# A change to a kernel

A Trainium2 kernel in raw Bass. Each change is traced through the code before it is run; then its result is given, and at the end why.

## The inputs

From the reference program:

~~~python
D_MODEL = 1024
BATCH = 1
SEQ = 512
DEPTH = 2
CHUNK = 64
N_MIXERS = 2
N_A = (DEPTH + 1) // 2
N_B = DEPTH // 2
N_HEADS_A = 16
HEAD_DIM_A = D_MODEL // N_HEADS_A
Q_BLOCK = 128
D_RNN = D_MODEL
N_BLOCKS_B = 8
BLOCK_B = D_RNN // N_BLOCKS_B
CONV_B = 4
LRU_C = 8.0
D_FF = 2816
CONV_F = 3
D_PLE = 256
LN_EPS = 1e-5
ALPHA = (2.0 * DEPTH) ** 0.25
BETA = (8.0 * DEPTH) ** -0.25
kernel_name = "fox_rglru_deepnorm_convffn_hybrid"
~~~

The reference program's inputs, by name, type and shape:

~~~text
x: float32 [1, 512, 1024]
p: float32 [2, 1, 512, 256]
a_w_in: float32 [1, 1024, 3088]
a_b_f: float32 [1, 16]
a_w_out: float32 [1, 1024, 1024]
b_w_in: float32 [1, 1024, 2048]
b_conv_w: float32 [1, 4, 1024]
b_conv_b: float32 [1, 1024]
b_w_a: float32 [1, 8, 128, 128]
b_b_a: float32 [1, 8, 128]
b_w_i: float32 [1, 8, 128, 128]
b_b_i: float32 [1, 8, 128]
b_lam: float32 [1, 1024]
b_w_out: float32 [1, 1024, 1024]
f_w_up: float32 [2, 1024, 5632]
f_conv_w: float32 [2, 3, 5632]
f_conv_b: float32 [2, 5632]
f_w_down: float32 [2, 2816, 1024]
ln1_g: float32 [2, 1024]
ln1_b: float32 [2, 1024]
ln2_g: float32 [2, 1024]
ln2_b: float32 [2, 1024]
ple_w: float32 [2, 256, 1024]
ple_gate_w: float32 [2, 1024, 1024]
ple_gate_b: float32 [2, 1024]
~~~

## The kernel

This version passes the check below. Parts that the changes do not touch are left out, as marked.

~~~python
from contextlib import ExitStack
import concourse.bass as bass
from concourse import mybir
F32 = mybir.dt.float32
F32R = mybir.dt.float32r
BF16 = mybir.dt.bfloat16
ALU = mybir.AluOpType
ACT = mybir.ActivationFunctionType
AX_X = mybir.AxisListType.X
P = 128
SEQ = 512
D_MODEL = 1024
DEPTH = 2
HEADS = 16
HEAD_DIM = D_MODEL // HEADS
D_FF = 2816
D_PLE = 256
CONV_F = 3
CONV_B = 4
LN_EPS = 1e-5
ALPHA = (2.0 * DEPTH) ** 0.25
KT = D_MODEL // P
FT = D_FF // P
PAIRS = HEADS // 2
QT = SEQ // P
UNIT = KT * P
TOGETHER = 5
OUT_TOGETHER = (5, 7)
SHIFT_TILES = 3
SLOTS = 4
TURN_AT = 2
FIRST_AT = (1, 1, 4, 5, 6)
SECOND_AT = (0, 0, 2, 3, 4)
PARTS_AT = 5
PLE_AT = (0, 1, 3)
MASKED = -3.0e38
LOG1P_TERMS = [1.0 / (2 * n + 1) for n in range(9)]
COLS = {}
def _columns():
    at = 0
    for layer in range(DEPTH):
        for name, n in (("ln1_g", KT), ("ln1_b", KT), ("ln2_g", KT), ("ln2_b", KT), ("gate_b", KT),
                        ("conv", 2 * FT * (CONV_F + 1))):
            COLS[name, layer] = at
            at += n
    for name, n in (("rg_conv", KT * (CONV_B + 1)), ("rg_ba", KT), ("rg_bi", KT), ("rg_lam", KT)):
        COLS[name] = at
        at += n
    return at
N_COLS = _columns()
class Phase:
    def __init__(self, slots, iters, widths, first, filled, lead):
        self.slots, self.iters, self.widths, self.first, self.filled, self.lead = (
            slots, iters, widths, first, filled, lead)
    def unit(self, i, r):
        return i * len(self.slots) + (self.first + r)
    def fills(self, i, r):
        s = self.slots[r]
        return i * self.slots.count(s) + (self.filled[s] + self.slots[:r + 1].count(s))
    def slot_free(self, i, r):
        return i * len(self.slots) + (self.first + r + 1 + SLOTS - self.lead[r])
    def done(self, i, r):
        return i * len(self.slots) + (self.first + r + 1 + SLOTS)
def plan():
    whole = [UNIT]
    down = [8 * P, 7 * P, 7 * P]
    want = [("qkv", [0, 1, 2], PAIRS, whole), ("out0", [0, 1, 2, 3], 2, whole),
            ("up0", [0, 1, 2, 3], 2 * FT // 4, whole), ("down0", [0, 1, 2] * 2, KT // 2, down),
# ... lines 69 to 75 left out
        before, at = list(filled), first
        for _ in range(iters):
# ... lines 78 to 85 left out
def hybrid_trunk_kernel(nc, xT, pT, w_square, w_down, w_forget, b_forget, w_lru, columns, outT):
    phases = plan()
    with ExitStack() as ctx:
        def sem(name):
            return ctx.enter_context(nc.semaphore(name))
        start = (nc.sbuf_base + 63) // 64 * 64
        size = 207 * 1024
        ctx.enter_context(nc.sbuf_tensor("arena", [P, size // 4], F32))
        at = [start]
        def place(name, shape, dt, where=None):
            n = 4 if dt != BF16 else 2
            for k in shape[1:]:
                n *= k
            n = (n + 63) // 64 * 64
            where = at if where is None else where
            t = nc.alloc_sbuf_tensor_at(name, shape, dt, offset=where[0])
            where[0] += n
            assert where[0] <= start + size, name
            return t
# ... lines 105 to 112 left out
        mean_of = place("mean_of", [P, P], F32)
# ... lines 114 to 118 left out
        less_shift = place("less_shift", [P, 1], F32)
# ... lines 120 to 122 left out
        squares = part_total
        shift = place("shift", [P, SEQ], F32)
        dist = place("dist", [P, 2, SEQ], F32)
        total = place("total", [P, SEQ], F32)
# ... lines 127 to 137 left out
        mix_hi = place("mix_hi", [P, KT, SEQ], F32R, a)
# ... lines 139 to 170 left out
        banks = [ctx.enter_context(nc.psum_tensor(f"bank{n}", [P, SEQ], F32)) for n in range(8)]
        c_dram = nc.dram_tensor("forget_rows", (HEADS, SEQ), F32, kind="Internal").ap()
# ... lines 173 to 188 left out
        part_sum, shift_done, shift_ready, parts_ready, sum_ready, mean_done, var_done, var_ready = (
            sem(n) for n in ("part_sum", "shift_done", "shift_ready", "parts_ready", "sum_ready", "mean_done",
                             "var_done", "var_ready"))
        dev_ready, diag_ready, spread_done, scaled = (
            sem(n) for n in ("dev_ready", "diag_ready", "spread_done", "scaled"))
# ... lines 194 to 206 left out
        def tail(widths, r):
            return sum(widths[:r % 3])
        def one(t, m):
            return t[:, m, :] if isinstance(m, int) else t[:, bass.ds(m, 1), :].rearrange("p a n -> p (a n)")
        def next_tiles(r):
            return ((), (0,), (1,), (2, 3))[r]
# ... lines 213 to 245 left out
        def _(pool):
# ... lines 247 to 264 left out
            for ph in phases.values():
                with pool.Fori(0, ph.iters) as i:
                    for r, s in enumerate(ph.slots):
# ... lines 268 to 274 left out
                        pool.tensor_tensor(w_lo[:, s, 0:w], stage[:, s, 0:w], w_hi[:, s, 0:w].bitcast(F32),
                                           ALU.subtract).then_inc(unit_split, 1)
        @block.tensor
        def _(pe):
            pe.sem_inc(unit_used, SLOTS)
            def unit_ready(ph, i, r):
                pe.wait_ge(unit_split, ph.done(i, r))
            def three(out, s, c, m_hi, m_lo, first, last):
                pe.matmul(out, w_hi[:, s, c:c + P], m_hi, start=first, stop=False)
                pe.matmul(out, w_hi[:, s, c:c + P], m_lo, start=False, stop=False)
                return pe.matmul(out, w_lo[:, s, c:c + P], m_hi, start=False, stop=last)
            def whole_tile(ph, i, r, bank, hi, lo, beside={}):
                unit_ready(ph, i, r)
                for k in range(KT):
                    if k - 1 in beside:
                        beside[k - 1]()
                    mm = three(banks[bank][:], ph.slots[r], k * P, hi[:, k, :], lo[:, k, :], k == 0, k == KT - 1)
                mm.then_inc(unit_used, 1)
            def norm_shift(n):
                pe.wait_ge(part_sum, n + 1)
                pe.matmul(banks[6][:], shift_of[:], part_total[:], start=True, stop=True).then_inc(shift_done, 1)
            def token_sums(c, src, weights, start, stop):
                for t in range(QT):
                    mm = pe.matmul(banks[6][:, c + t:c + t + 1], src[:, t * P:(t + 1) * P], weights,
                                   start=start and t == 0, stop=stop, skip_group_check=True)
                return mm
            def norm_parts(n):
                pe.wait_ge(parts_ready, n + 1)
                pe.matmul(banks[7][:], mean_of[:], total[:], start=True, stop=False)
                token_sums(0, shift, less_shift[:], True, False)
                token_sums(0, total, mean_of[:, 0:1], False, False)
                token_sums(QT, squares, mean_of[:, 0:1], False, False)
            def norm_mean(n):
                pe.wait_ge(sum_ready, n + 1)
                pe.matmul(banks[7][:], mean_of[:], x[:, KT - 1, :], start=False, stop=True).then_inc(mean_done, 1)
                token_sums(0, x[:, KT - 1, :], mean_of[:, 0:1], False, True)
            def norm_square(n):
                pe.wait_ge(square_done, (n + 1) * KT)
                token_sums(QT, dist[:, (KT - 1) % 2, :], mean_of[:, 0:1], False, True).then_inc(var_done, 1)
            def norm_spread(n):
                for t in range(QT):
                    pe.wait_ge(diag_ready, n * QT + t + 1)
                    mm = pe.matmul(banks[6][:, t * P:(t + 1) * P], mean_of[:], dist[:, 0, t * P:(t + 1) * P],
                                   start=True, stop=True, skip_group_check=True)
                mm.then_inc(spread_done, 1)
            pe.wait_ge(inputs_loaded, 64)
            pe.wait_ge(consts_set, 1)
            for k in range(KT):
                mm = pe.matmul(banks[0][0:HEADS, :], wf[:, k, :], x[:, k, :], start=(k == 0), stop=(k == KT - 1))
            mm.then_inc(fg_done, 1)
            qkv = phases["qkv"]
            S_AT = [(3, 384), (4, 0), (3, 0), (2, 0)]
            def project(j, r, bank, beside={}):
                whole_tile(qkv, j, r, bank, x_hi, x_lo, beside)
            def scores(j, h):
                pe.wait_ge(exp_ready, j * 8 + (h * 4))
                if h == 0:
                    pe.wait_ge(q_read, j + 1)
                    pe.wait_ge(kv_read, j * 2 + 2)
                    pe.wait_ge(row_loaded, j * 16 + 16)
                for t in (3, 2, 0, 1):
                    bank, c = S_AT[t]
                    w = (t + 1) * P
                    pe.matmul(banks[bank][:, c:c + w], q_ext[0:HEAD_DIM + 1, h, t * P:(t + 1) * P],
                              k_ext[0:HEAD_DIM + 1, h, 0:w], start=True, stop=False, skip_group_check=True)
                    mm = pe.matmul(banks[bank][:, c + w - P:c + w], ident_bf[:], mask_bf[:], start=False,
                                   stop=True, skip_group_check=True)
                mm.then_inc(s_done, 1)
            PT_AT = [(5, 0), (6, 0), (5, 0), (5, 256)]
            def turn_probs(j, h, step):
                if step == 0:
                    pe.wait_ge(probs_ready, j * 2 + (h + 1))
                pe.wait_ge(pt_read, j * 6 + (h * 3 + max(step, 1)))
                for kt in ((0,), (1,), (2, 3))[step]:
                    bank, c = PT_AT[kt]
                    for t in range(kt, QT):
                        a0 = (t * (t + 1) // 2 + kt) * P
                        mm = pe.transpose(banks[bank][:, c + (t - kt) * P:c + (t - kt + 1) * P],
                                          probs[:, h, a0:a0 + P], ident[:])
                mm.then_inc(pt_done, 1)
            def sum_values(j, h, tiles):
                if h == 0 and tiles[0] == 0:
                    pe.wait_ge(vt_read, j + 1)
                for kt in tiles:
                    w, c0 = (QT - kt) * P, sum(QT - t for t in range(kt)) * P
                    pe.wait_ge(pt_read, j * 6 + (h * 3 + min(kt, 2) + 2))
                    mm = pe.matmul(banks[7][h * HEAD_DIM:(h + 1) * HEAD_DIM, kt * P:SEQ],
                                   v_tok[:, kt, h * HEAD_DIM:(h + 1) * HEAD_DIM], probs_t[:, c0:c0 + w],
                                   start=(kt == 0), stop=(kt == QT - 1), skip_group_check=True)
                if tiles[-1] == QT - 1:
                    mm.then_inc(pv_done, 1)
            def turn_values(j):
                pe.wait_ge(kv_read, j * 2 + 2)
                pe.wait_ge(o_read, j + 1)
                for t in range(QT):
                    mm = pe.transpose(banks[7][:, t * P:(t + 1) * P], v_chan[:, t * P:(t + 1) * P], ident[:])
                mm.then_inc(vt_done, 1)
            def head(j, h, at):
                steps = (lambda: turn_probs(j, h, 0), lambda: turn_probs(j, h, 1),
                         lambda: turn_probs(j, h, 2), lambda: sum_values(j, h, (0, 1)),
                         lambda: sum_values(j, h, (2, 3)))
                beside = {}
                for k, step in zip(at, steps):
                    beside.setdefault(k, []).append(step)
                return {k: (lambda todo=todo: [step() for step in todo]) for k, todo in beside.items()}
# ... lines 380 to 393 left out
            EARLY_OUT = [(k, r) for r in range(3) for k in range(KT - 1)]
            def early_out(r, beside):
                unit_ready(phases["out0"], 0, r)
                for k, _ in EARLY_OUT[:KT - 1]:
                    if r == 0:
                        pe.wait_ge(mix_lo_ready, k + 1)
                    three(banks[r][:], phases["out0"].slots[r], k * P, mix_hi[:, k, :], mix_lo[:, k, :],
                          k == 0, False)
                    if k in beside:
                        beside[k]()
            scores(PAIRS - 1, 0)
            pe.wait_ge(kv_read, PAIRS * 2)
            early_out(0, {TURN_AT: lambda: turn_values(PAIRS - 1)})
            scores(PAIRS - 1, 1)
            early_out(1, head(PAIRS - 1, 0, FIRST_AT))
            pe.wait_ge(exp_ready, PAIRS * 8)
            early_out(2, head(PAIRS - 1, 1, SECOND_AT))
            def square_phase(name, hi, lo, ready, count, together, between=None, bank_free=None, started=(),
                             beside_last={}):
                ph = phases[name]
                for r in range(4):
                    unit_ready(ph, 0, r)
                    pe.wait_ge(tile_read[name], r + 1)
                steps = [(k, r) for k in range(together) for r in range(4)]
                steps += [(k, r) for r in range(4) for k in range(together, KT)]
                steps = [step for step in steps if step not in started]
                waited = set()
                for k, r in steps:
                    if k == 0 and bank_free is not None:
                        bank_free(r)
                    if k not in waited:
                        waited.add(k)
                        pe.wait_ge(ready, count + k + 1)
                    mm = three(banks[r][:], ph.slots[r], k * P, hi[:, k, :], lo[:, k, :], k == 0, k == KT - 1)
                    if k == KT - 1:
                        mm.then_inc(unit_used, 1)
                if between is not None:
                    between()
                with pe.Fori(1, ph.iters) as i:
                    for r in range(4):
                        pe.wait_ge(tile_read[name], i * 4 + (r + 1))
                        whole_tile(ph, i, r, r, hi, lo, beside_last if r == 3 else {})
            def down_tile(name, layer, i, half, beside=None):
                ph = phases[name]
                pe.wait_ge(tile_read[name], i * 2 + (half + 1))
                k = 0
                for part in range(3):
                    r = half * 3 + part
                    unit_ready(ph, i, r)
                    for c in range(ph.widths[r] // P):
                        if k >= FT - 4:
                            pe.wait_ge(h_lo_ready, layer * FT + 2 + k + 1)
                        mm = three(banks[half][:], ph.slots[r], c * P, h_hi[:, k, :], h_lo[:, k, :],
                                   k == 0, k == FT - 1)
                        k += 1
                    mm.then_inc(unit_used, 1)
                    if part == 1 and beside is not None:
                        beside()
            def down_rounds(name, layer, a, b):
                with pe.Fori(a, b) as i:
                    for half in range(2):
                        down_tile(name, layer, i, half)
            def ple_tiles(name, layer, a, b):
                ph = phases[name]
                for m in range(a, b):
                    r, c = m // 4, m % 4
                    if c == 0:
                        unit_ready(ph, 0, r)
                    pe.wait_ge(p_lo_ready, (layer + 1) * 2)
                    if m >= 4:
                        pe.wait_ge(tile_read[name], m - 3)
                    for k in range(2):
                        mm = three(banks[2 + m % 4][:], ph.slots[r], (c * 2 + k) * P, p_hi[:, k, :], p_lo[:, k, :],
                                   k == 0, k == 1)
                    mm.then_inc(emb_done, 1)
                    if c == 3:
                        pe.wait_ge(emb_done, layer * KT + m + 1)
                        pe.sem_inc(unit_used, 1)
                if b == KT:
                    pe.wait_ge(tile_read[name], KT - 2)
            def rest_of_layer(layer):
                square_phase(f"out{layer}", mix_hi, mix_lo, mix_lo_ready, layer * KT,
                             OUT_TOGETHER[layer], lambda: norm_shift(2 * layer), rg_bank_free if layer else None, () if layer else EARLY_OUT,
                             {PARTS_AT: lambda: norm_parts(2 * layer)})
                norm_mean(2 * layer)
                norm_square(2 * layer)
                norm_spread(2 * layer)
                square_phase(f"up{layer}", x_hi, x_lo, x_lo_ready, (layer * 3 + 1) * KT, TOGETHER)
                pe.wait_ge(tile_read[f"up{layer}"], 4 + 2 * FT - 2)
                down_rounds(f"down{layer}", layer, 0, KT // 4)
                norm_shift(2 * layer + 1)
                down_rounds(f"down{layer}", layer, KT // 4, KT // 2 - 1)
                down_tile(f"down{layer}", layer, KT // 2 - 1, 0)
                down_tile(f"down{layer}", layer, KT // 2 - 1, 1, lambda: norm_parts(2 * layer + 1))
                ple_tiles(f"ple{layer}", layer, 0, PLE_AT[0])
                norm_mean(2 * layer + 1)
                ple_tiles(f"ple{layer}", layer, PLE_AT[0], PLE_AT[1])
                norm_square(2 * layer + 1)
                ple_tiles(f"ple{layer}", layer, PLE_AT[1], PLE_AT[2])
                norm_spread(2 * layer + 1)
                ple_tiles(f"ple{layer}", layer, PLE_AT[2], KT)
                square_phase(f"gate{layer}", x_hi, x_lo, x_lo_ready, (layer * 3 + 2) * KT, TOGETHER)
            def rg_bank_free(r):
                pe.wait_ge((rg_x_read, rg_g_read)[r // 2], KT + 1 + r % 2)
            rest_of_layer(0)
            rg = phases["rg"]
            pe.sem_inc(rg_gates, 2)
            def rg_gate_products(i, half):
                pe.wait_ge(rg_conv, i * 2 + (half + 1))
                pe.wait_ge(lru_w_loaded[half], (i + 1) * 16)
                pe.wait_ge(rg_sig, i * 2 + (half + 1))
                pe.matmul(banks[4 + half * 2][:], w_ai[:, half, 0:P], conv_x[:, half, :], start=True, stop=True)
                pe.matmul(banks[5 + half * 2][:], w_ai[:, half, P:2 * P], conv_x[:, half, :], start=True,
                          stop=True).then_inc(rg_gates, 1)
            def rg_round(i, first):
                for r in range(4):
                    if first:
                        pe.wait_ge(tile_read["gate0"], 4 + KT - 3 + r)
                    if r == 0 and first:
                        pe.wait_ge(x_lo_ready, 3 * KT + 1)
                    pe.wait_ge((rg_x_read, rg_g_read)[r // 2], i * 2 + (r % 2 + 1))
                    whole_tile(rg, i, r, r, next_hi, next_lo,
                               {k: (lambda k=k: pe.wait_ge(x_lo_ready, 3 * KT + k + 2)) for k in range(KT - 1)}
                               if first and r == 0 else {})
                    if r == 2:
                        rg_gate_products(i, 0)
                        rg_gate_products(i, 1)
            rg_round(0, True)
            with pe.Fori(1, rg.iters) as i:
                rg_round(i, False)
            rest_of_layer(1)
        @block.vector
        def _(dve):
            def log1p_twice(q, e, den, q2, acc):
                dve.tensor_scalar(den, e, 2.0, None, ALU.add)
                dve.drain()
                dve.reciprocal(q2, den)
                dve.drain()
                dve.tensor_tensor(q, e, q2, ALU.mult)
                dve.drain()
                dve.tensor_tensor(q2, q, q, ALU.mult)
                dve.drain()
                dve.tensor_scalar(acc, q2, LOG1P_TERMS[-1], None, ALU.mult)
                dve.drain()
                for c in LOG1P_TERMS[-2:0:-1]:
                    dve.scalar_tensor_tensor(acc, acc, c, q2, ALU.add, ALU.mult)
                    dve.drain()
                dve.scalar_tensor_tensor(acc, acc, LOG1P_TERMS[0], q, ALU.add, ALU.mult)
                dve.drain()
            def norm_tile(n, m):
                xm = x[:, m, :]
                dve.tensor_tensor(dist[:, m % 2, :], xm, shift[:], ALU.subtract).then_inc(dist_ready, 1)
            def layer_norm(n, layer, g):
                dve.wait_ge(mean_done, n + 1)
                dve.tensor_tensor(x[:, 0, :], x[:, 0, :], banks[7][:], ALU.subtract)
                dve.wait_ge(var_done, n + 1)
                dve.tensor_copy(norm_stat[:, 0:QT], banks[6][:, 0:QT])
                dve.drain()
                dve.tensor_tensor(norm_stat[:, 0:QT], banks[6][:, 0:QT], norm_stat[:, 0:QT], ALU.mult)
                dve.drain()
                dve.tensor_tensor(norm_stat[:, QT:2 * QT], banks[6][:, QT:2 * QT], norm_stat[:, 0:QT],
                                  ALU.subtract).then_inc(var_ready, 1)
                dve.wait_ge(dev_ready, n + 1)
                dve.reciprocal(norm_stat[:, 0:QT], norm_stat[:, QT:2 * QT])
                dve.drain()
                for t in range(QT):
                    dve.tensor_scalar(dist[:, 0, t * P:(t + 1) * P], ident[:], norm_stat[:, t:t + 1],
                                      float(D_MODEL), ALU.mult, ALU.mult).then_inc(diag_ready, 1)
                dve.wait_ge(spread_done, n + 1)
                for m in range(KT + 1):
                    if m < KT:
                        c = COLS[g, layer] + m
                        dve.scalar_tensor_tensor(x[:, m, :], x[:, m, :], cols[:, c:c + 1], banks[6][:],
                                                 ALU.mult, ALU.mult).then_inc(scaled, 1)
                    if m < KT - 1:
                        dve.tensor_tensor(x[:, m + 1, :], x[:, m + 1, :], banks[7][:], ALU.subtract)
                    if m > 0:
                        dve.wait_ge(x_hi_ready, (x_round[0] * KT) + m)
                        dve.tensor_tensor(x_lo[:, m - 1, :], x[:, m - 1, :], x_hi[:, m - 1, :].bitcast(F32),
                                          ALU.subtract).then_inc(x_lo_ready, 1)
                    dve.drain()
                x_round[0] += 1
            x_round = [0]
            def residual_phase(name, n, per_round, units):
                ph = phases[name]
                def residual(i, r, add_from, add_to):
                    dve.wait_ge(unit_used, ph.done(i, (r + 1) * units - 1))
                    xm = x[:, bass.ds(i * per_round + r, 1), :].rearrange("p a n -> p (a n)") \
                        if not isinstance(i, int) else x[:, i * per_round + r, :]
                    dve.scalar_tensor_tensor(xm, xm, ALPHA, banks[r][:], ALU.mult,
                                             ALU.add).then_inc(tile_read[name], 1)
                    dve.drain()
                    if add_from is not None:
                        dve.tensor_tensor(add_to, add_from, xm, ALU.add)
                def add_square(m, first):
                    dve.wait_ge(square_done, n * KT + m + 1)
                    if first:
                        dve.tensor_copy(squares[:], dist[:, 0, :])
                    else:
                        dve.tensor_tensor(squares[:], squares[:], dist[:, m % 2, :], ALU.add)
                    dve.drain()
# ... lines 595 to 614 left out
            for m in range(KT):
                dve.wait_ge(x_hi_ready, m + 1)
                dve.tensor_tensor(x_lo[:, m, :], x[:, m, :], x_hi[:, m, :].bitcast(F32),
                                  ALU.subtract).then_inc(x_lo_ready, 1)
            x_round[0] = 1
            dve.wait_ge(fg_done, 1)
# ... lines 621 to 632 left out
            def queries(j):
                dve.wait_ge(unit_used, phases["qkv"].done(j, 0))
                dve.wait_ge(s_done, j * 2)
                for h in range(2):
                    dve.tensor_scalar(q_ext[0:HEAD_DIM, h, :], banks[0][h * HEAD_DIM:(h + 1) * HEAD_DIM, :],
                                      HEAD_DIM ** -0.5, None, ALU.mult)
                dve.drain()
                dve.sem_inc(q_read, 1)
            def maxima(j, h):
                dve.wait_ge(s_done, j * 2 + (h + 1))
                for t, (bank, c) in ((3, (2, 0)), (2, (3, 0)), (0, (3, 384)), (1, (4, 0))):
                    mx = dve.tensor_reduce(stat[:, h, t:t + 1], banks[bank][:, c:c + (t + 1) * P], AX_X, ALU.max,
                                           negate=True)
                    mx.then_inc(max_ready, 1)
            def normalise(j, h):
                dve.wait_ge(exp_ready, j * 8 + (h * 4 + 4))
                dve.reciprocal(stat[:, h, 8:12], stat[:, h, 4:8])
                dve.drain()
                for t in range(QT):
                    a0, w = t * (t + 1) // 2 * P, (t + 1) * P
                    nm = dve.tensor_scalar(probs[:, h, a0:a0 + w], probs[:, h, a0:a0 + w],
                                           stat[:, h, 8 + t:9 + t], None, ALU.mult)
                dve.drain()
                dve.sem_inc(probs_ready, 1)
            def mixed(j):
                dve.wait_ge(mix_hi_ready, j + 1)
                lo = mix_lo[:, bass.ds(j, 1), :].rearrange("p a n -> p (a n)")
                hi = mix_hi[:, bass.ds(j, 1), :].rearrange("p a n -> p (a n)")
                dve.tensor_tensor(lo, banks[7][:], hi.bitcast(F32), ALU.subtract)
                dve.drain()
                dve.sem_inc(mix_lo_ready, 1)
                dve.sem_inc(o_read, 1)
# ... lines 665 to 684 left out
            def conv_ffn(layer):
                name = f"up{layer}"
                base = COLS["conv", layer]
                with dve.Fori(0, FT // 2) as i:
                    for half in range(2):
                        for part in (1, 0):
                            r = half * 2 + part
                            c = (i * 4 + r) * (CONV_F + 1) + base
                            t = tmp[:, r, :]
                            dve.wait_ge(conv_first, layer * 2 * FT + i * 4 + (half * 2 + (2 - part)))
                            dve.scalar_tensor_tensor(t[:, 1:SEQ], banks[r][:, 0:SEQ - 1], cols[:, bass.ds(c + 1, 1)],
                                                     t[:, 1:SEQ], ALU.mult, ALU.add)
                            dve.drain()
                            dve.scalar_tensor_tensor(t[:, 2:SEQ], banks[r][:, 0:SEQ - 2], cols[:, bass.ds(c, 1)],
                                                     t[:, 2:SEQ], ALU.mult, ALU.add).then_inc(conv_done, 1)
                            dve.wait_ge(conv_done, layer * 2 * FT + i * 4 + (half * 2 + (2 - part)))
                        dve.sem_inc(tile_read[name], 2)
                        n = layer * FT + i * 2 + (half + 1)
                        dve.wait_ge(gelu_done, n)
                        dve.tensor_tensor(tmp[:, half * 2, :], tmp[:, half * 2, :], tmp[:, half * 2 + 1, :],
                                          ALU.mult).then_inc(h_ready, 1)
                        dve.wait_ge(h_hi_ready, n)
                        lo = h_lo[:, bass.ds(i * 2 + half, 1), :].rearrange("p a n -> p (a n)")
                        hi = h_hi[:, bass.ds(i * 2 + half, 1), :].rearrange("p a n -> p (a n)")
                        dve.tensor_tensor(lo, tmp[:, half * 2, :], hi.bitcast(F32), ALU.subtract)\
                            .then_inc(h_lo_ready, 1)
            def embed(layer):
                for k in range(2):
                    dve.wait_ge(p_hi_ready, layer * 2 + k + 1)
                    dve.tensor_tensor(p_lo[:, k, :], p_in[:, k, :], p_hi[:, k, :].bitcast(F32),
                                      ALU.subtract).then_inc(p_lo_ready, 1)
            def gate(layer):
                last = layer == DEPTH - 1
                with dve.Fori(0, 2) as i:
                    for r in range(4):
                        m = i * 4 + r
                        xm = x[:, bass.ds(m, 1), :].rearrange("p a n -> p (a n)")
                        dve.wait_ge(gated, i * 4 + (layer * KT + r + 1))
                        dve.tensor_tensor(tmp[:, r, :], tmp[:, r, :],
                                          emb[:, bass.ds(m, 1), :].rearrange("p a n -> p (a n)"), ALU.mult)
                        dve.drain()
                        dve.tensor_tensor(xm, xm, tmp[:, r, :], ALU.add).then_inc(emb_added, 1)
                        dve.drain()
                        if not last:
                            for m in next_tiles(r):
                                dve.wait_ge(x_hi_ready, i * 4 + (x_round[0] * KT + m + 1))
                                dve.tensor_tensor(one(next_lo, i * 4 + m), one(x, i * 4 + m),
                                                  one(next_hi, i * 4 + m).bitcast(F32),
                                                  ALU.subtract).then_inc(x_lo_ready, 1)
                x_round[0] += not last
            def rest_of_layer(layer):
                residual_phase(f"out{layer}", 2 * layer, 4, 1)
                dve.sem_inc(tile_read[f"up{layer}"], 4)
                layer_norm(2 * layer, layer, "ln1_g")
                dve.sem_inc(tile_read[f"down{layer}"], 2)
                conv_ffn(layer)
                embed(layer)
                residual_phase(f"down{layer}", 2 * layer + 1, 2, 3)
                layer_norm(2 * layer + 1, layer, "ln2_g")
                gate(layer)
# ... lines 745 to 755 left out
            dve.drain()
            dve.tensor_scalar(lz, lam4[:, 5, :], -2.0, None, ALU.mult).then_inc(lam_abs, 1)
            dve.sem_inc(h_lo_ready, 2)
            dve.sem_inc(emb_added, 4)
# ... lines 760 to 763 left out
            def rg_convolve(i, half):
                c = (i * 2 + half) * (CONV_B + 1) + COLS["rg_conv"]
                dve.wait_ge(rg_first, i * 2 + (half + 1))
                for lag in range(1, CONV_B):
                    dve.scalar_tensor_tensor(conv_x[:, half, lag:SEQ], banks[half][:, 0:SEQ - lag],
                                             cols[:, bass.ds(c + (CONV_B - 1 - lag), 1)],
                                             conv_x[:, half, lag:SEQ], ALU.mult, ALU.add)
                    dve.drain()
                dve.sem_inc(rg_x_read, 1)
                dve.sem_inc(rg_conv, 1)
            def rg_input(i, half):
                dve.wait_ge(rg_sig, i * 2 + (half + 3))
                dve.tensor_tensor(gate_i[:, half, :], gate_i[:, half, :], conv_x[:, half, :], ALU.mult)
            def rg_scan(i, half):
                dve.wait_ge(rg_sqrt, i * 2 + (half + 1))
                dve.scalar_tensor_tensor(drive[:], decay[:, half, :], 1.0, half_t[:, half, :], ALU.add, ALU.mult)
                dve.drain()
                dve.tensor_tensor(drive[:], drive[:], gate_i[:, half, :], ALU.mult)
                dve.drain()
                dve.tensor_tensor_scan(state[:, half, :], decay[:, half, :], drive[:], 0.0, ALU.mult, ALU.add)
                dve.drain()
            def rg_output(i, half):
                dve.wait_ge(rg_gelu, i * 2 + (half + 1))
                dve.tensor_tensor(state[:, half, :], state[:, half, :], gelu_g[:, half, :],
                                  ALU.mult).then_inc(rg_y, 1)
            def rg_low(i, half):
                dve.wait_ge(mix_hi_ready, i * 2 + (half + 1 + KT))
                m = i * 2 + half
                dve.tensor_tensor(one(mix_lo, m), state[:, half, :], one(mix_hi, m).bitcast(F32),
                                  ALU.subtract).then_inc(mix_lo_ready, 1)
            with dve.Fori(0, KT // 2) as i:
                for step in (rg_convolve, rg_input, rg_scan, rg_output, rg_low):
# ... lines 796 to 799 left out
        def _(act):
            x_round = [0]
            def norm_squares(n):
                act.wait_ge(shift_done, n + 1)
                act.copy(shift[:], banks[6][:]).then_inc(shift_ready, 1)
                for m in range(KT):
                    act.wait_ge(dist_ready, n * KT + m + 1)
                    act.activation(dist[:, m % 2, :], dist[:, m % 2, :], ACT.Square).then_inc(square_done, 1)
            def layer_norm(n, layer, b, beside=None):
                act.wait_ge(var_ready, n + 1)
                act.activation(norm_stat[:, QT:2 * QT], norm_stat[:, QT:2 * QT], ACT.Sqrt,
                               bias=LN_EPS).then_inc(dev_ready, 1)
                for m in range(KT):
                    c = COLS[b, layer] + m
                    act.wait_ge(scaled, n * KT + m + 1)
                    act.activation(x_hi[:, m, :], x[:, m, :], ACT.Identity, bias=cols[:, c:c + 1])
                    act.activation(x[:, m, :], x[:, m, :], ACT.Identity,
                                   bias=cols[:, c:c + 1]).then_inc(x_hi_ready, 1)
                    if beside is not None and m < KT // 2:
                        beside(m)
# ... lines 820 to 827 left out
            def keys(j, scored):
                act.wait_ge(unit_used, phases["qkv"].done(j, 1))
                if scored:
                    act.wait_ge(s_done, j * 2)
                act.dma_start(k_ext[HEAD_DIM:HEAD_DIM + 1, :, :],
                              c_dram.rearrange("(j h) n -> j h n", h=2)[bass.ds(j, 1), :, :]).then_inc(row_loaded, 16)
                for h in range(2):
                    act.copy(k_ext[0:HEAD_DIM, h, :], banks[1][h * HEAD_DIM:(h + 1) * HEAD_DIM, :])
                act.drain()
                act.sem_inc(kv_read, 1)
            def values(j, turned):
                act.wait_ge(unit_used, phases["qkv"].done(j, 2))
                if turned:
                    act.wait_ge(vt_done, j)
                act.copy(v_chan[:], banks[0][:]).then_inc(kv_read, 1)
            def token_values(j):
                act.wait_ge(vt_done, j + 1)
                act.copy(v_tok[:].rearrange("p t c -> p (t c)"), banks[7][:]).then_inc(vt_read, 1)
            def exponentials(j, h, weighed):
                if weighed:
                    act.wait_ge(pt_done, j * 6 - (3 - h * 3))
                for n, (t, (bank, c)) in enumerate(((3, (2, 0)), (2, (3, 0)), (0, (3, 384)), (1, (4, 0)))):
                    act.wait_ge(max_ready, j * 8 + (h * 4 + max(n + 1, 3 if n in (1, 2) else 0)))
                    a0, w = t * (t + 1) // 2 * P, (t + 1) * P
                    act.activation(probs[:, h, a0:a0 + w], banks[bank][:, c:c + w], ACT.Exp,
                                   bias=stat[:, h, t:t + 1], accum_out=stat[:, h, 4 + t:5 + t])
                    act.drain()
                    act.sem_inc(exp_ready, 1)
            def turned_probs(j, h, weighed):
                for step, (bank, a0, w) in enumerate(((5, 0, 512), (6, 512, 384), (5, 896, 384))):
                    act.wait_ge(pt_done, j * 6 + (h * 3 + step + 1))
                    if step == 0 and weighed:
                        act.wait_ge(pv_done, j * 2 + h)
                    act.copy(probs_t[:, a0:a0 + w], banks[bank][:, 0:w]).then_inc(pt_read, 1)
            def outputs(j):
                act.wait_ge(pv_done, j * 2 + 2)
                act.copy(mix_hi[:, bass.ds(j, 1), :].rearrange("p a n -> p (a n)"), banks[7][:])\
                    .then_inc(mix_hi_ready, 1)
            def attend(j, j_next, project_it, first):
                exponentials(j, 0, not first)
                token_values(j)
                exponentials(j, 1, not first)
                turned_probs(j, 0, not first)
                if project_it:
                    keys(j_next, True)
                turned_probs(j, 1, True)
                outputs(j)
                if project_it:
                    values(j_next, True)
# ... lines 877 to 883 left out
            def conv_ffn(layer):
                name = f"up{layer}"
                base = COLS["conv", layer]
                with act.Fori(0, FT // 2) as i:
                    for half in range(2):
                        act.wait_ge(unit_used, phases[name].done(i, half * 2 + 1))
                        act.wait_ge(h_lo_ready, i * 2 + (layer * FT + half + 1))
                        for part in (1, 0):
                            r = half * 2 + part
                            c = (i * 4 + r) * (CONV_F + 1) + base
                            act.activation(tmp[:, r, :], banks[r][:], ACT.Identity, bias=cols[:, bass.ds(c + 3, 1)],
                                           scale=cols[:, bass.ds(c + 2, 1)]).then_inc(conv_first, 1)
                        act.wait_ge(conv_done, i * 4 + (layer * 2 * FT + half * 2 + 1))
                        act.activation(tmp[:, half * 2 + 1, :], tmp[:, half * 2 + 1, :],
                                       ACT.Gelu_apprx_tanh).then_inc(gelu_done, 1)
                        act.wait_ge(h_ready, i * 2 + (layer * FT + half + 1))
                        act.copy(h_hi[:, bass.ds(i * 2 + half, 1), :].rearrange("p a n -> p (a n)"),
                                 tmp[:, half * 2, :]).then_inc(h_hi_ready, 1)
            def embedding_input(layer):
                act.wait_ge(unit_used, phases[f"up{layer}"].done(2 * FT // 4 - 1, 3))
                act.wait_ge(h_lo_ready, layer * FT + 2 + FT)
                act.dma_start(p_in[:], pT[layer]).then_inc(p_loaded, 16)
                act.wait_ge(p_loaded, 16 * (layer + 1))
                for k in range(2):
                    act.copy(p_hi[:, k, :], p_in[:, k, :]).then_inc(p_hi_ready, 1)
            def embedding(layer, a, b):
                for m in range(a, b):
                    act.wait_ge(emb_done, layer * KT + m + 1)
                    act.copy(emb[:, m, :], banks[2 + m % 4][:]).then_inc(tile_read[f"ple{layer}"], 1)
            def gate(layer):
                name = f"gate{layer}"
                with act.Fori(0, 2) as i:
                    for r in range(4):
                        act.wait_ge(unit_used, phases[name].done(i, r))
                        act.wait_ge(emb_added, i * 4 + (layer * KT + r + 1))
                        act.activation(tmp[:, r, :], banks[r][:], ACT.Sigmoid,
                                       bias=cols[:, bass.ds(i * 4 + (COLS["gate_b", layer] + r), 1)])\
                            .then_inc(gated, 1)
                        act.drain()
                        act.sem_inc(tile_read[name], 1)
                        if layer < DEPTH - 1:
                            for m in next_tiles(r):
                                act.wait_ge(emb_added, i * 4 + (4 + layer * KT + m + 1))
                                act.copy(one(next_hi, i * 4 + m), one(x, i * 4 + m)).then_inc(x_hi_ready, 1)
            def rest_of_layer(layer):
                norm_squares(2 * layer)
                layer_norm(2 * layer, layer, "ln1_b")
                conv_ffn(layer)
                embedding_input(layer)
                norm_squares(2 * layer + 1)
                embedding(layer, 0, PLE_AT[2])
                act.sem_inc(tile_read[f"gate{layer}"], 4)
                layer_norm(2 * layer + 1, layer, "ln2_b",
                           lambda m: embedding(layer, KT // 2 + m if m else PLE_AT[2], KT // 2 + m + 1))
                gate(layer)
            act.wait_ge(lam_abs, 1)
            act.activation(lam4[:, 1, :], lam4[:, 1, :], ACT.Exp, scale=-1.0).then_inc(lam_exp, 1)
            rest_of_layer(0)
            act.wait_ge(lam_abs, 2)
            act.sem_inc(rg_sig, 2)
            act.sem_inc(rg_g_read, 2)
            rg = phases["rg"]
            def col(c):
                return cols[:, c:c + 1] if isinstance(c, int) else cols[:, bass.ds(c, 1)]
            def rg_blocks(i, reused):
                if reused:
                    act.wait_ge(rg_y, i * 2)
                for half in range(2):
                    c = (i * 2 + half) * (CONV_B + 1) + COLS["rg_conv"]
# ... lines 953 to 964 left out
                for half in range(2):
                    at = bass.ds(i * 2 + half, 1) if not isinstance(i, int) else slice(half, half + 1)
                    act.activation(decay[:, half, :], gate_r[:, half, :], ACT.Exp, scale=lam4[:, 0, at])
                    act.activation(half_t[:, half, :], gate_r[:, half, :], ACT.Tanh, scale=lam4[:, 5, at])
# ... lines 969 to 976 left out
                for half in range(2):
                    act.wait_ge(rg_y, i * 2 + (half + 1))
                    act.copy(one(mix_hi, i * 2 + half), state[:, half, :]).then_inc(mix_hi_ready, 1)
            rg_blocks(0, False)
            with act.Fori(1, rg.iters) as i:
                rg_blocks(i, True)
            rest_of_layer(1)
def _tiles(w):
    k, n = w.shape[0] // P, w.shape[1] // P
    return w.reshape(k, P, n, P).transpose(2, 1, 0, 3).reshape(n, P, k * P)
def _per_channel(v):
    return v.reshape(-1, P).T
def kernel(**inputs):
# ... lines 990 to 996 left out
    def rest(layer):
        up = _tiles(g["f_w_up"][layer])
        out = [up[half * FT + j] for j in range(FT) for half in range(2)]
        ple = _tiles(g["ple_w"][layer])
        out += [np.concatenate([ple[4 * n + c] for c in range(4)], axis=1) for n in range(2)]
        return out + list(_tiles(g["ple_gate_w"][layer]))
# ... lines 1003 to 1007 left out
    for layer in range(DEPTH):
# ... lines 1009 to 1029 left out
    ins = [nc.dram_tensor(n, a.shape, F32, kind="ExternalInput").ap() for n, a in arrays.items()]
    out = nc.dram_tensor("outT", (KT, P, SEQ), F32, kind="ExternalOutput").ap()
# ... lines 1032 to 1035 left out
~~~

## The check

Each version is built for the chip and then run in the instruction-level simulator with its race detector on. The run must end, and the outputs must be finite and agree with the reference within bounds. A version can fail by a data race, a semaphore race, a deadlock, NaN or inf, wrong values, a read of memory that it has not written, or a refusal by the build. The simulator fills memory that was never written with NaN and refuses most reads of bytes that still belong to an earlier tile.

## Change 1, to the kernel above

~~~diff
--- before.py
+++ after.py
@@ -31,8 +31,9 @@
 TURN_AT = 2
 FIRST_AT = (1, 1, 4, 5, 6)
 SECOND_AT = (0, 0, 2, 3, 4)
-PARTS_AT = 5
-PLE_AT = (0, 1, 3)
+PARTS_AT = 4
+PLE_AT = (1, 3)
+WARM = (2, 4, 6)
 MASKED = -3.0e38
 LOG1P_TERMS = [1.0 / (2 * n + 1) for n in range(9)]
 COLS = {}
@@ -298,25 +299,31 @@
                     mm = pe.matmul(banks[6][:, c + t:c + t + 1], src[:, t * P:(t + 1) * P], weights,
                                    start=start and t == 0, stop=stop, skip_group_check=True)
                 return mm
-            def norm_parts(n):
-                pe.wait_ge(parts_ready, n + 1)
-                pe.matmul(banks[7][:], mean_of[:], total[:], start=True, stop=False)
-                token_sums(0, shift, less_shift[:], True, False)
-                token_sums(0, total, mean_of[:, 0:1], False, False)
-                token_sums(QT, squares, mean_of[:, 0:1], False, False)
-            def norm_mean(n):
+            def norm_parts(n, step):
+                if step == 0:
+                    pe.wait_ge(parts_ready, n + 1)
+                    pe.matmul(banks[7][:], mean_of[:], total[:], start=True, stop=False)
+                    token_sums(0, shift, less_shift[:], True, False)
+                if step == 1:
+                    token_sums(0, total, mean_of[:, 0:1], False, False)
+                if step == 2:
+                    token_sums(QT, squares, mean_of[:, 0:1], False, False)
+            def norm_sums(n):
                 pe.wait_ge(sum_ready, n + 1)
-                pe.matmul(banks[7][:], mean_of[:], x[:, KT - 1, :], start=False, stop=True).then_inc(mean_done, 1)
                 token_sums(0, x[:, KT - 1, :], mean_of[:, 0:1], False, True)
-            def norm_square(n):
+                keep_warm(WARM[0])
                 pe.wait_ge(square_done, (n + 1) * KT)
                 token_sums(QT, dist[:, (KT - 1) % 2, :], mean_of[:, 0:1], False, True).then_inc(var_done, 1)
+                pe.matmul(banks[7][:], mean_of[:], x[:, KT - 1, :], start=False, stop=True).then_inc(mean_done, 1)
             def norm_spread(n):
                 for t in range(QT):
                     pe.wait_ge(diag_ready, n * QT + t + 1)
                     mm = pe.matmul(banks[6][:, t * P:(t + 1) * P], mean_of[:], dist[:, 0, t * P:(t + 1) * P],
                                    start=True, stop=True, skip_group_check=True)
                 mm.then_inc(spread_done, 1)
+            def keep_warm(count):
+                for _ in range(count):
+                    pe.matmul(banks[5][:], mix_hi[:, 0, 0:P], mix_hi[:, 0, :], start=True, stop=True)
             pe.wait_ge(inputs_loaded, 64)
             pe.wait_ge(consts_set, 1)
             for k in range(KT):
@@ -433,7 +440,7 @@
                     for r in range(4):
                         pe.wait_ge(tile_read[name], i * 4 + (r + 1))
                         whole_tile(ph, i, r, r, hi, lo, beside_last if r == 3 else {})
-            def down_tile(name, layer, i, half, beside=None):
+            def down_tile(name, layer, i, half, beside={}):
                 ph = phases[name]
                 pe.wait_ge(tile_read[name], i * 2 + (half + 1))
                 k = 0
@@ -443,12 +450,12 @@
                     for c in range(ph.widths[r] // P):
                         if k >= FT - 4:
                             pe.wait_ge(h_lo_ready, layer * FT + 2 + k + 1)
+                        if k - 1 in beside:
+                            beside[k - 1]()
                         mm = three(banks[half][:], ph.slots[r], c * P, h_hi[:, k, :], h_lo[:, k, :],
                                    k == 0, k == FT - 1)
                         k += 1
                     mm.then_inc(unit_used, 1)
-                    if part == 1 and beside is not None:
-                        beside()
             def down_rounds(name, layer, a, b):
                 with pe.Fori(a, b) as i:
                     for half in range(2):
@@ -474,24 +481,24 @@
             def rest_of_layer(layer):
                 square_phase(f"out{layer}", mix_hi, mix_lo, mix_lo_ready, layer * KT,
                              OUT_TOGETHER[layer], lambda: norm_shift(2 * layer), rg_bank_free if layer else None, () if layer else EARLY_OUT,
-                             {PARTS_AT: lambda: norm_parts(2 * layer)})
-                norm_mean(2 * layer)
-                norm_square(2 * layer)
+                             {PARTS_AT + step: (lambda step=step: norm_parts(2 * layer, step)) for step in range(3)})
+                norm_sums(2 * layer)
+                keep_warm(WARM[1])
                 norm_spread(2 * layer)
+                keep_warm(WARM[2])
                 square_phase(f"up{layer}", x_hi, x_lo, x_lo_ready, (layer * 3 + 1) * KT, TOGETHER)
                 pe.wait_ge(tile_read[f"up{layer}"], 4 + 2 * FT - 2)
                 down_rounds(f"down{layer}", layer, 0, KT // 4)
                 norm_shift(2 * layer + 1)
                 down_rounds(f"down{layer}", layer, KT // 4, KT // 2 - 1)
                 down_tile(f"down{layer}", layer, KT // 2 - 1, 0)
-                down_tile(f"down{layer}", layer, KT // 2 - 1, 1, lambda: norm_parts(2 * layer + 1))
+                down_tile(f"down{layer}", layer, KT // 2 - 1, 1,
+                          {2 * KT - 4 + 2 * step: (lambda step=step: norm_parts(2 * layer + 1, step)) for step in range(3)})
                 ple_tiles(f"ple{layer}", layer, 0, PLE_AT[0])
-                norm_mean(2 * layer + 1)
+                norm_sums(2 * layer + 1)
                 ple_tiles(f"ple{layer}", layer, PLE_AT[0], PLE_AT[1])
-                norm_square(2 * layer + 1)
-                ple_tiles(f"ple{layer}", layer, PLE_AT[1], PLE_AT[2])
                 norm_spread(2 * layer + 1)
-                ple_tiles(f"ple{layer}", layer, PLE_AT[2], KT)
+                ple_tiles(f"ple{layer}", layer, PLE_AT[1], KT)
                 square_phase(f"gate{layer}", x_hi, x_lo, x_lo_ready, (layer * 3 + 2) * KT, TOGETHER)
             def rg_bank_free(r):
                 pe.wait_ge((rg_x_read, rg_g_read)[r // 2], KT + 1 + r % 2)
@@ -544,8 +551,6 @@
                 xm = x[:, m, :]
                 dve.tensor_tensor(dist[:, m % 2, :], xm, shift[:], ALU.subtract).then_inc(dist_ready, 1)
             def layer_norm(n, layer, g):
-                dve.wait_ge(mean_done, n + 1)
-                dve.tensor_tensor(x[:, 0, :], x[:, 0, :], banks[7][:], ALU.subtract)
                 dve.wait_ge(var_done, n + 1)
                 dve.tensor_copy(norm_stat[:, 0:QT], banks[6][:, 0:QT])
                 dve.drain()
@@ -559,6 +564,8 @@
                 for t in range(QT):
                     dve.tensor_scalar(dist[:, 0, t * P:(t + 1) * P], ident[:], norm_stat[:, t:t + 1],
                                       float(D_MODEL), ALU.mult, ALU.mult).then_inc(diag_ready, 1)
+                dve.wait_ge(mean_done, n + 1)
+                dve.tensor_tensor(x[:, 0, :], x[:, 0, :], banks[7][:], ALU.subtract)
                 dve.wait_ge(spread_done, n + 1)
                 for m in range(KT + 1):
                     if m < KT:
@@ -931,10 +938,10 @@
                 conv_ffn(layer)
                 embedding_input(layer)
                 norm_squares(2 * layer + 1)
-                embedding(layer, 0, PLE_AT[2])
+                embedding(layer, 0, PLE_AT[1])
                 act.sem_inc(tile_read[f"gate{layer}"], 4)
                 layer_norm(2 * layer + 1, layer, "ln2_b",
-                           lambda m: embedding(layer, KT // 2 + m if m else PLE_AT[2], KT // 2 + m + 1))
+                           lambda m: embedding(layer, KT // 2 + m if m else PLE_AT[1], KT // 2 + m + 1))
                 gate(layer)
             act.wait_ge(lam_abs, 1)
             act.activation(lam4[:, 1, :], lam4[:, 1, :], ACT.Exp, scale=-1.0).then_inc(lam_exp, 1)
~~~

### Trace

1. Hunks in order.
- Constants: `PARTS_AT = 4`, `PLE_AT = (1, 3)`, new `WARM`.
- PE norm helpers: `norm_parts` takes a step. `norm_mean` and `norm_square` merge into `norm_sums`, which does the bank 6 sums first and the bank 7 matmul last. New `keep_warm` reads `mix_hi[:, 0, :]` and writes bank 5.
- `down_tile`: `beside` becomes a dictionary keyed by k.
- PE `rest_of_layer`: new calls, and ple ranges 0..1, 1..3 and 3..8.
- DVE `layer_norm`: the `mean_done` wait and the `x[:, 0, :]` subtraction move from the top to after the diagonal writes.
- ACT: `embedding` bounds use `PLE_AT[1]`.

2. Steps of `norm_parts` in the out phase. `{PARTS_AT + step ...}` gives keys 4, 5, 6. `whole_tile` fires `beside[k - 1]()` at k = 5, 6, 7, all within KT = 8. `pe.Fori(1, ph.iters)` with iters 2 makes one trip, so each step runs once, at r = 3. Each lambda binds `step=step`. Step 0 waits for `parts_ready`, now at k = 5. The sender is in `residual_phase`, which is partly left out. `total` excludes tile 7, since `norm_sums` adds `x[:, KT - 1, :]` separately. Tiles 0..6 are output slots before r = 3, whose `unit_used` increments are already issued. No cycle is visible.

3. Steps in the last down tile. Keys 2*8-4+2*step are 12, 14, 16, and they fire at k = 13, 15, 17. FT = 22, and the parts cover k 0..7, 8..14 and 15..21, so all three fire once. Other callers get `{}` and `in` works on it. The wait at k = 13 needs tile 6, the earlier half, whose three `unit_used` increments precede in PE order. The loader can stall behind held slots, but PE needs only DVE and ACT here. Closed by `dve.wait_ge(unit_used, ph.done(i, (r + 1) * units - 1))`, which for half 0 names its last unit.

4. Accumulation in banks 6 and 7. Does splitting the sums break the flags? In bank 6, `start=start and t == 0` is true only for the first shift column. By the Trainium skill's PSUM page that clears the bits of the whole bank in the written quadrants, so later columns overwrite and then add. No other start lands in bank 6 before `norm_spread`. Bank 7 gets its start in step 0 and its stop in `norm_sums`, and no intervening printed matmul writes bank 7. `keep_warm` uses bank 5. Values are unchanged.

5. `norm_sums` against DVE. `var_done` comes from the last square sum, after the `x[:, KT - 1, :]` sums, so columns 0..7 of bank 6 are complete. PE then writes bank 7 while DVE reads bank 6, a different bank. `mean_done` is on the bank 7 matmul, the last PE read of `x[:, 7, :]`. DVE changes x only after that wait. Ordered. Could it deadlock? DVE needs `var_done`, then `dev_ready` from ACT, then gives `diag_ready`, then needs `mean_done`, which PE issues without needing DVE again. It cannot.

6. Bank 5 for `keep_warm`. Earlier reader: `turned_probs` copies bank 5 at steps 0 and 2. For j = 7, h = 1, `sum_values` waits for `pt_read` >= 42 + 7 = 49. The first `turn_probs` waits for 1 with no copy yet made, so the count starts one ahead, and 49 means all 48 copies. Bank 5 is free at out0. In layer 1, bank 5 was last used by half 0's gate product in rg. Its ACT reader lies in the omitted part of `rg_blocks`, though out1 depends on `mix_lo_ready`, which follows that output chain. In the ple phase, tile 0 uses bank 2, the warm matmuls use bank 5, tiles 1 and 2 use banks 3 and 4, and tile 3 restarts bank 5 on the same engine. Layer 0's tile 7 copy was awaited long before layer 1. No collision follows from the printed lines.

7. Operand bytes of `keep_warm`. `mix_hi` is F32R on both sides, 128 by 128 stationary and 128 by 512 moving, a legal pair. At the out calls the tile was written by ACT and PE waited through `mix_lo_ready`. `place("mix_hi", ..., a)` uses a separate cursor, so its bytes may be shared. The second `norm_sums` runs beside ACT's `emb` copies, and where `emb` lies is left out. No finding is taken from that.

8. Ple bounds. ACT copies 0..2 by `embedding(layer, 0, PLE_AT[1])`, then m = 0 in `layer_norm` covers 3..4, m = 1 covers 5, m = 2 covers 6, and m = 3 covers 7. That is all eight. PE makes 0 before `norm_sums`, 1 and 2 before `norm_spread`, 3..7 after. ACT's `layer_norm` first needs `var_ready`, whose chain uses only `norm_sums`. No wait is circular: tile 4 needs `tile_read` 1, given by copy 0. ACT reaches `embedding(3)` after one `scaled`, which needs `spread_done`, before PE's tile 3. Consistent.

9. The moved DVE block. After the change the stream is:
`dve.tensor_tensor(x[:, 0, :], x[:, 0, :], banks[7][:], ALU.subtract)`
`dve.wait_ge(spread_done, n + 1)`
`dve.scalar_tensor_tensor(x[:, 0, :], x[:, 0, :], cols..., banks[6][:], ...)` at m = 0.
The second instruction reads the 512 columns that the first writes. What orders them? The subtraction has no `then_inc`. There is no `dve.drain()` between them. Before the change the subtraction was followed by several drains around `norm_stat`, so the read was fenced. Those drains now all precede the subtraction.

10. Does `spread_done` stand in as a fence? It is raised by PE's fourth spread matmul, which waits for `diag_ready` up to n*4 + 4. Those increments come from the `tensor_scalar` instructions before the subtraction. PE can raise `spread_done` while the subtraction is pending, so it says nothing of the subtraction's completion. `mean_done` is earlier still.

11. Does the DVE queue suffice? The Trainium skill's VectorE page warns that the pipeline flush does not make a same-engine read after write safe: without a semaphore or an intervening op, the tail of the tile was measured stale. A wait is not an intervening datapath op. The rest of the stream respects this: inside the m loop, the subtraction for tile m + 1 is closed by the `dve.drain()` at the end of each trip before trip m + 1 reads it. Tile 0 alone lost its fence, in all four norms. The write-after-write on `x[:, 0, :]` is unfenced too.

12. Weighing. The PE reordering, flags, bank 5 and ple counts close on printed lines, and the `mix_hi` overlay stays undecided. The tile 0 read after write is unordered on every schedule and is met at the first norm, n = 0, before any possible overlay conflict in the ple phase. The forecast is a data race on `x[:, 0, :]` between the subtraction and the scaling on VectorE.

Verdict before the run: it fails with a data race (chance of passing: 8 in 100).

### Result

The version failed with a data race.

~~~text
RaceCondition: Single-core race (core 0)
READ(x_49) without proper synchronization with prior op WRITE(x_49) which is DVE instruction #251, but this READ is only synchronized with DVE instructions through #250.
Prior Instruction I-4864 : DVE TensorTensor wait:S[mean_done]>=1 out=[dt.float32@x_49_set:[[4096, 128], [1, 512]]] in=[dt.float32@x_49_set:[[4096, 128], [1, 512]], dt.float32@bank7_set:[[512, 128], [1, 512]]] op=AluOpType.subtract 
Current Instruction I-4866 : DVE TensorScalarPtr wait:S[spread_done]>=1 out=[dt.float32@x_49_set:[[4096, 128], [1, 512]]] in=[dt.float32@x_49_set:[[4096, 128], [1, 512]], dt.float32@cols_55_set:[[496, 128], [1, 1]], dt.float32@bank6_set:[[512, 128], [1, 512]]] op0=AluOpType.mult reverse0=False op1=AluOpType.mult reverse1=False apply_transpose=False is_tensor_scalar_addr=False is_scalar_tensor_tensor=True is_tensor_tensor_scan=False negate_second_output=False  update:S[scaled]++1
~~~

## Trying a fix

Step 9 found it: I-4864 is the moved `banks[7]` subtraction and the failing read, I-4866, is the `m = 0` scaling. DVE instruction #251 has no covering fence, since synchronisation reaches #250 only. A `dve.drain()` between them supplies it; later tiles already have one.

~~~diff
--- before.py
+++ after.py
@@ -567,4 +567,5 @@
                 dve.wait_ge(mean_done, n + 1)
                 dve.tensor_tensor(x[:, 0, :], x[:, 0, :], banks[7][:], ALU.subtract)
+                dve.drain()
                 dve.wait_ge(spread_done, n + 1)
                 for m in range(KT + 1):
~~~

The drain completes the tile 0 subtraction before the scaling reads and rewrites those columns, in all four norms. It adds no count, wait or byte, and PE's spread matmuls do not depend on it. The open risk is a fault hidden behind the first: `keep_warm` reads `mix_hi` in the ple phase, where its bytes may be shared with a tile ACT writes. The surrounding printed counts close, so a pass is likelier. Chance of passing: 80 in 100.

The patched version read memory that it had not written, or went out of bounds.

~~~text
RuntimeError: Attempt to read data for sbuf tensor mix_hi_75 (id: 33) accessed memory that's potentially conflicting with
  - h_hi_73 (line 102, 
~~~

### A second try, on top of the first

The race is gone; the drain held, and the overlay left undecided in steps 7 and 12 now shows. The message is cut: it names a read of `mix_hi_75` on bytes conflicting with `h_hi_73`, but not the instruction. `conv_ffn` fills `h_hi` after the first norm. In the second norm of the layer `norm_sums(2 * layer + 1)` calls `keep_warm(WARM[0])`, which reads `mix_hi[:, 0, :]` from bytes that now belong to `h_hi`. The new helper set this off. The first norm's three calls precede the up products, hence every `h_hi` write, and stay valid. The repair can give the second norm a live F32R operand. `p_hi` fits: ple tile 0 has already waited for `p_lo_ready`, and later ple tiles still read it. Whether `p_hi` stays free of overlay there is not printed.

~~~diff
--- before.py
+++ after.py
@@ -312,5 +312,5 @@
                 pe.wait_ge(sum_ready, n + 1)
                 token_sums(0, x[:, KT - 1, :], mean_of[:, 0:1], False, True)
-                keep_warm(WARM[0])
+                keep_warm(WARM[0], p_hi if n % 2 else mix_hi)
                 pe.wait_ge(square_done, (n + 1) * KT)
                 token_sums(QT, dist[:, (KT - 1) % 2, :], mean_of[:, 0:1], False, True).then_inc(var_done, 1)
@@ -322,7 +322,7 @@
                                    start=True, stop=True, skip_group_check=True)
                 mm.then_inc(spread_done, 1)
-            def keep_warm(count):
+            def keep_warm(count, src=mix_hi):
                 for _ in range(count):
-                    pe.matmul(banks[5][:], mix_hi[:, 0, 0:P], mix_hi[:, 0, :], start=True, stop=True)
+                    pe.matmul(banks[5][:], src[:, 0, 0:P], src[:, 0, :], start=True, stop=True)
             pe.wait_ge(inputs_loaded, 64)
             pe.wait_ge(consts_set, 1)
~~~

In the second norm the warm matmuls read `p_hi`, which ACT has completed and PE has waited for, and nothing printed rewrites it before the ple products end. Bank 5 is overwritten by ple tile 3 with a fresh start, so no value changes. No count or allocation moves. The remaining risk is an ordering on bank 5 or an overlay that rests on left-out lines; a pass is likely. Chance of passing: 86 in 100.

The patched version passed the check.

The run confirms both hunks together: the drain orders tile 0 and `p_hi` is a readable source in the second norm (the patched version was not run on a chip). The patch cures both faults and keeps every `WARM` count; it gives up only VectorE's freedom to run on past the tile 0 subtraction. That `p_hi` is F32R rests on its `.bitcast(F32)` in `embed`, as its placement is left out. No other place to mend shows.

## Why change 1 failed

Two rules decide the case. The first comes from the race message, and the Trainium skill's VectorE page agrees: VectorE's own flush does not make a same-engine read after write safe. Before the change, the drains around `norm_stat` stood between the subtraction and the scaling.

The second comes from the check: most reads through one tile of bytes that now belong to another are refused, even if the product is thrown away. Before the change PE read `mix_hi` only in the out phases, ahead of that layer's `h_hi` writes, so the shared bytes were safe.

A chip may be exposed to the first fault too, but the page's stale cases are a `[P,1]` operand and a read of the tail alone; whether this read, which starts at the tile's first column, would be stale is not run. A chip has no such refusal for the second: those warm products land in bank 5, which ple tile 3 starts afresh, so by the printed lines they reach no output. For that fault the move to `p_hi` makes the read legal in the simulator and changes no output value.

The trace in hindsight. The forecast was right about the first fault. Steps 9 to 11 decided it: the lost drains, a `spread_done` that does not cover the subtraction, and the page's warning on same-engine reads.

Steps 7 and 12 left the `mix_hi` overlay undecided, and it proved to be a second fault hidden behind the first. Step 7 looked to `emb`, whose place is left out; the tile that the run named was `h_hi`. The printed `conv_ffn` shows that `h_hi` is filled between the two norms, but not that it shares those bytes.

Step 2 leaned on `residual_phase`, and step 6 on `rg_blocks` and on an unseen initial `pt_read` increment, so step 12 said too much in writing that the PE reordering and bank 5 close on printed lines. The passing run settles the split `norm_parts`, the merged `norm_sums`, the new ple bounds and the use of bank 5 for the simulator, with all warm matmuls in place.

To carry over. When a VectorE instruction is moved below a series of drains, check that a drain, or a wait on a semaphore raised by that instruction or by a later VectorE datapath instruction, still stands before the next read of its output. A wait on another engine covers only the VectorE work that engine had waited for, directly or through another engine. When a helper that reads a fixed tile is called in several phases, check at each call that the tile still owns its bytes, even if the result is thrown away.
